# A change to a kernel

A Trainium2 kernel in Tile for eight cores. Each change is traced through the code before it is run; then its result is given, and at the end why.

## The inputs

From the reference program:

~~~python
D_MODEL = 2048
BATCH = 1
SEQ = 512
DEPTH = 1
HEAD_DIM = 128
ATTN_HEADS = 8
ATTN_KV_HEADS = 2
ATTN_WIDTH = ATTN_HEADS * HEAD_DIM
KV_WIDTH = ATTN_KV_HEADS * HEAD_DIM
DN_HEADS = 8
DN_KEY_DIM = 128
DN_VAL_DIM = 128
DN_KEY_WIDTH = DN_HEADS * DN_KEY_DIM
DN_VAL_WIDTH = DN_HEADS * DN_VAL_DIM
MIX_WIDTH = ATTN_WIDTH + DN_VAL_WIDTH
N_DIR = 2
DN_QKV_WIDTH = 2 * DN_KEY_WIDTH + DN_VAL_WIDTH
IN_WIDTH = ATTN_WIDTH + 2 * KV_WIDTH + DN_QKV_WIDTH + DN_VAL_WIDTH + 2 * N_DIR * DN_HEADS
SHORT_CONV = 3
FFN_CONV = 3
D_FF = 5632
GRID_W = 64
ROPE_THETA = 10000.0
Q_BLOCK = 128
DN_CHUNK = 64
NORM_EPS = 1e-6
N_MOD = 6
kernel_name = "hymba_axial_gqa_gated_deltanet_convffn_adaln"
_drawn_inputs = setup_float32
def setup_float32(seed: int = 0) -> dict:
    key = jax.random.key(0)
    ks = jax.random.split(key, 17)
    f32 = jnp.float32
    nrm = lambda k_, shape, s: jax.random.normal(k_, shape, f32) * s
    x = jax.random.normal(ks[0], (BATCH, SEQ, D_MODEL), f32)
    c = jax.random.normal(ks[1], (BATCH, D_MODEL), f32)
    w_ada = nrm(ks[2], (DEPTH, D_MODEL, N_MOD * D_MODEL), D_MODEL ** -0.5)
    b_ada = nrm(ks[3], (DEPTH, N_MOD * D_MODEL), 0.02)
    w_in = nrm(ks[4], (DEPTH, D_MODEL, IN_WIDTH), D_MODEL ** -0.5)
    attn_q_norm = 1.0 + nrm(ks[5], (DEPTH, HEAD_DIM), 0.02)
    attn_k_norm = 1.0 + nrm(ks[6], (DEPTH, HEAD_DIM), 0.02)
    dn_conv_w = nrm(ks[7], (DEPTH, SHORT_CONV, DN_QKV_WIDTH), SHORT_CONV ** -0.5)
    dn_A_log = jnp.log(jax.random.uniform(ks[8], (DEPTH, N_DIR, DN_HEADS), f32, 1.0, 16.0))
    dt = jnp.exp(jax.random.uniform(ks[9], (DEPTH, N_DIR, DN_HEADS), f32,
                                    float(np.log(1e-3)), float(np.log(1e-1))))
    dn_dt_bias = dt + jnp.log(-jnp.expm1(-dt))
    dn_norm_w = 1.0 + nrm(ks[10], (DEPTH, DN_VAL_DIM), 0.02)
    w_out = nrm(ks[11], (DEPTH, MIX_WIDTH, D_MODEL), MIX_WIDTH ** -0.5)
    w_up = nrm(ks[12], (DEPTH, D_MODEL, 2 * D_FF), D_MODEL ** -0.5)
    w_ffn_conv = nrm(ks[13], (DEPTH, FFN_CONV, 2 * D_FF), FFN_CONV ** -0.5)
    b_ffn_conv = nrm(ks[14], (DEPTH, 2 * D_FF), 0.02)
    w_down = nrm(ks[15], (DEPTH, D_FF, D_MODEL), D_FF ** -0.5)
    final_norm = 1.0 + nrm(ks[16], (D_MODEL,), 0.02)
    return {"x": x, "c": c, "w_ada": w_ada, "b_ada": b_ada, "w_in": w_in,
            "attn_q_norm": attn_q_norm, "attn_k_norm": attn_k_norm, "dn_conv_w": dn_conv_w,
            "dn_A_log": dn_A_log, "dn_dt_bias": dn_dt_bias, "dn_norm_w": dn_norm_w,
            "w_out": w_out, "w_up": w_up, "w_ffn_conv": w_ffn_conv, "b_ffn_conv": b_ffn_conv,
            "w_down": w_down, "final_norm": final_norm}
def setup_float32(seed=0):
    import zlib
    import numpy as np
    out = dict(_drawn_inputs(seed))
    spreads = {}
    factors = {'attn_q_norm': 8.0,
     'attn_k_norm': 8.0,
     'dn_norm_w': 7.012,
     'b_ffn_conv': 4.912,
     'final_norm': 2.906}
    for name, (base, spread) in spreads.items():
        noise = np.random.default_rng([zlib.crc32(name.encode()), seed]).standard_normal(out[name].shape)
        drawn = base * np.exp(spread * noise) if base else spread * noise
        out[name] = __import__('jax').numpy.asarray(drawn.astype(out[name].dtype))
    for name, factor in factors.items():
        out[name] = (out[name] * factor).astype(out[name].dtype)
    return out
def setup_inputs():
    return {k: jnp.asarray(v).astype(jnp.bfloat16) for k, v in setup_float32(0).items()}
~~~

## The kernel

This version passes the check below.

~~~python
import math
import ml_dtypes
import numpy as np
import concourse.bass as bass
from concourse import mybir
AF = mybir.ActivationFunctionType
ALU = mybir.AluOpType
BF = mybir.dt.bfloat16
F32 = mybir.dt.float32
MUL, ADD, SUB, MAX, MIN = ALU.mult, ALU.add, ALU.subtract, ALU.max, ALU.min
P = 128
S = 512
D = 2048
KT = 16
EPS = 1e-6
HD = 128
FW = 704
AW = 1024
KVW = 256
HOFF = KT * 2 * 704 * 2
KB = 1024
UPSEG = ((0, 704, 0), (640, 704, 704), (0, 640, 768))
def upcol(i):
    return i * P if i < 5 else (768 + (i - 5) * P if i < 10 else 640)
def input_shard_spec():
    return {"w_down": (None, ("core_a", "core_b", "hbm"), None)}
def _consts():
    i = np.arange(P)
    k, j = i[:, None], i[None, :]
    blk = 16
    kb, jb = k // blk, j // blk
    c = {}
    c["ident"] = (k == j)
    c["ones"] = np.ones((P, P))
    c["cmF"] = (k > j)
    c["cmB"] = (k < j)
    c["triF"] = (k <= j)
    c["triB"] = (k >= j)
    c["negF"] = np.where(k > j, -30000.0, 0.0)
    c["negB"] = np.where(k < j, -30000.0, 0.0)
    c["bdF"] = (kb == jb) & (k < j)
    c["bdB"] = (kb == jb) & (k > j)
    c["obF"] = kb < jb
    c["obB"] = kb > jb
    rot = np.zeros((P, P))
    for base in (0, 64):
        for a in range(32):
            rot[base + 32 + a, base + a] = -1.0
            rot[base + a, base + 32 + a] = 1.0
    c["rot"] = rot
    c["bsum"] = (k % 16) == (j % 16)
    names = list(c)
    arr = np.concatenate([np.asarray(c[n], np.float32) for n in names], axis=1)
    pos = np.arange(S)
    inv = 10000.0 ** (-np.arange(0, 64, 2, dtype=np.float32) / 64.0)
    ar = (pos // 64).astype(np.float32)[:, None] * inv
    ac = (pos % 64).astype(np.float32)[:, None] * inv
    cosT = np.concatenate([np.cos(ar), np.cos(ar), np.cos(ac), np.cos(ac)], 1).T
    sinT = np.concatenate([np.sin(ar), np.sin(ar), np.sin(ac), np.sin(ac)], 1).T
    sel = np.zeros((P, 2, 32), np.float32)
    for s_ in range(8):
        for q in range(16):
            for e in range(2):
                sel[s_ * 16 + q, e, e * 16 + q] = 1.0
    arr = np.concatenate([arr, sel.reshape(P, 64), cosT, sinT], axis=1)
    return names, arr.astype(ml_dtypes.bfloat16)
M2K = {"P1": "w1", "Q1": "w2", "OT": "w4", "G1": "w5", "N": "w0", "NT": "w1", "H1": "w2", "NT2": "w3", "N2": "w5",
       "HH": "x0", "zv": "x1", "nw": "x2", "qdec": "x3", "Aq": "x4", "kdec": "x5",
       "Q2": "x6", "P2": "x7", "Q4": "x8", "P4": "x9", "G2": "x10", "Q8": "x11", "G4": "x12", "G8": "x13",
       "EB1": "x8", "EQ1": "x9", "EOT": "x10", "H2": "x6", "NT4": "x7",
       "ET": "x14", "zk": "x15", "keg": "x16", "ktv": "x17"}
M2K = {k: (v[0], int(v[1:])) for k, v in M2K.items()}
WOFF = {"dk": 84, "dq": 88, "dv": 92, "av": 96, "ak": 100, "aq": 104, "dz": 108, "gt": 112}
SILU, LNEXP = "silu_and_others", "natural_log_exp_and_others"
def kernel(tc, ins, outs):
    nc = tc.nc
    ctx_pools = []
    def pool(name, bufs=1, psum=False):
        g = tc.psum_pool(name=name, bufs=bufs) if psum else tc.sbuf_pool(name=name, bufs=bufs)
        p = g.__enter__()
        ctx_pools.append(g)
        return p
    pid = nc.sync.partition_id()
    vpid = nc.vector.partition_id()
    cst = pool("cst")
    M = pool("M")
    wk = pool("wk")
    psA = pool("psA", 3, True)
    psB = pool("psB", 3, True)
    psH = pool("psH", 1, True)
    psO = pool("psO", 1, True)
    dn = pool("dn")
    PS = {"mm": psA, "t": psB, "h": psH, "o": psO}
    def mt_(name, shape, off, dt=BF):
        return M.tile(shape, dt, name=name, offset=int(off * KB))
    def mm(out, lhsT, rhs, start=True, stop=True):
        return nc.tensor.matmul(out, lhsT, rhs, start=start, stop=stop)
    NOSYNC = mybir.DependencyInfo(mybir.DependencyClass.NoSync, mybir.DependencyReason.DATA)
    table = {"cur": None, "pre": None, "since": []}
    def use_table(need):
        if table["cur"] == need:
            return
        p = nc.scalar.preload_act_table_set(need)
        for i in table["since"]:
            tc.add_manual_dep(p.ins, i.ins.name, NOSYNC, reason="act table order")
        if table["pre"] is not None:
            tc.add_manual_dep(p.ins, table["pre"].ins.name, NOSYNC, reason="act table order")
        table.update(cur=need, pre=p, since=[])
    def act(out, in_, f, **kw):
        need = {AF.Silu: SILU, AF.Exp: LNEXP, AF.Ln: LNEXP}.get(f)
        if need:
            use_table(need)
        i = nc.scalar.activation(out, in_, f, **kw)
        if need:
            tc.add_manual_dep(i.ins, table["pre"].ins.name, NOSYNC, reason="act table order")
            table["since"].append(i)
        return i
    def after(i, *prev):
        for p in prev:
            tc.add_manual_dep(i.ins, p.ins.name, NOSYNC, reason="queue order")
        return i
    def warm(n, rhs, tag, *prev):
        ps = bankf(tag)
        for _ in range(n):
            i = after(mm(ps[:], ident, rhs), *prev)
        return i
    lastld = [None]
    def load(out, in_):
        i = nc.sync.dma_start(out=out, in_=in_)
        if lastld[0] is not None:
            tc.add_manual_dep(i.ins, lastld[0].ins.name, NOSYNC, reason="load order")
        lastld[0] = i
        return i
    def bankf(tag="mm"):
        return PS[tag].tile([P, S], F32, name=tag, tag=tag)
    def bankh(tag="t"):
        return PS[tag].tile([P, 1024], BF, name=tag, tag=tag)
    V = nc.vector
    G = nc.gpsimd
    flip = [0]
    def evac(out, in_):
        flip[0] ^= 1
        if flip[0]:
            V.tensor_copy(out, in_)
        else:
            act(out, in_, AF.Copy)
    use_table(SILU)
    names, arr = _consts()
    NCONST = arr.shape[1]
    cdram = nc.inline_tensor(arr, name="kconsts")
    ctile = cst.tile([P, len(names) * P + 64], BF, name="ctile")
    C = {n: ctile[:, i * P:(i + 1) * P] for i, n in enumerate(names)}
    o0 = len(names) * P
    sel = ctile[:, o0:o0 + 64].rearrange("p (j m) -> p j m", j=2)
    o1 = o0 + 64
    rope = mt_("rope", [P, 2 * S], 74)
    cosT, sinT = rope[:, 0:S], rope[:, S:2 * S]
    identt = cst.tile([P, P], BF, name="identt")
    ident = identt[:]
    bs16 = C["bsum"][:, 0:16]
    GRP = [list(range(8))]
    modr = cst.tile([32, P], F32, name="modr")
    mod2r = cst.tile([64, P], F32, name="mod2r")
    kvall = mt_("kvall", [P, 8, 2 * P], 76)
    x_in = ins["x"]
    crow = cst.tile([KT, P], BF, name="crow")
    load(crow[:], ins["c"][0].rearrange("(k p) -> k p", p=P))
    nc.scalar.dma_start(out=identt[:], in_=cdram[:, 0:P])
    badaR = cst.tile([6, 256], BF, name="badaR")
    xt = mt_("xt", [P, 4, D], 121)
    for t in range(3):
        load(xt[:, t, :], x_in[0, t * P:(t + 1) * P, :])
        if t == 0:
            load(badaR[:], ins["b_ada"][0].rearrange("(j r c) -> j r c", j=6, r=8)[:, bass.ds(pid, 1), :].squeeze(1))
    wada_v = ins["w_ada"][0].rearrange("(k p) (j r c) -> p k j r c", p=P, j=6, r=8)
    ada_t = {}
    def load_ada(j, off):
        ada_t[j] = mt_(f"ada{j}", [P, KT, 256], off)
        load(ada_t[j][:], wada_v[:, :, j, bass.ds(pid, 1), :].squeeze(2))
    load_ada(1, 137)
    load_ada(0, 145)
    load(xt[:, 3, :], x_in[0, 3 * P:4 * P, :])
    win = ins["w_in"][0].rearrange("(k p) c -> p k c", p=P)
    QKV0 = AW + 2 * KVW
    Z0 = QKV0 + 3072
    G0 = Z0 + 1024
    wq = {}
    def load_w(name, base, idx, n=P, after=None):
        t = mt_("w_" + name, [P, KT, n], WOFF[name])
        if after is not None:
            V.tensor_copy(t[0:1, 0, 0:1], after)
        load(t[:], win[:, :, bass.ds(idx * n + base, n)] if idx is not None else win[:, :, base:base + n])
        wq[name] = t
    load_w("gt", G0, None, 32)
    rowsT = cst.tile([P, P], BF, name="rowsT")
    V.memset(rowsT[:], 0.0)
    load(rowsT[0:9, :], ins["dn_conv_w"][0].rearrange("t (a h c) -> (t a) h c", a=3, h=8)[:, bass.ds(pid, 1), :].squeeze(1))
    load(rowsT[9:10, :], ins["attn_q_norm"][0:1, :])
    load(rowsT[10:11, :], ins["attn_k_norm"][0:1, :])
    dtb = cst.tile([P, 16], BF, name="dtb")
    load(dtb[:], ins["dn_dt_bias"].rearrange("a b c -> a (b c)").to_broadcast([P, 16]))
    alog = cst.tile([P, 16], BF, name="alog")
    load(alog[:], ins["dn_A_log"].rearrange("a b c -> a (b c)").to_broadcast([P, 16]))
    identf = cst.tile([P, P], F32, name="identf")
    V.tensor_copy(identf[:], ident)
    cc_g = tc.collective(replica_groups=GRP, shared_outs=[modr[:], kvall[:], mod2r[:]], sems=3)
    cc = cc_g.__enter__()
    def allgather(cc, dst, src, pat, sem, acq):
        inc = cc.remote_dma_broadcast_einops(dst, src, remote_sem=sem, repeat=pat)
        cc.wait_inc(sem, inc, acquire=[acq])
    def alltoall(cc, dst, src, pat, sem, acq):
        inc = cc.remote_dma_broadcast_einops(dst, src, remote_sem=sem, rearrange=pat)
        cc.wait_inc(sem, inc, acquire=[acq])
    pt = bankh()
    nc.tensor.transpose(pt[:, 0:KT], crow[:], ident[0:KT, 0:KT])
    cT = cst.tile([P, KT], BF, name="cT")
    act(cT[:], pt[:, 0:KT], AF.Silu)
    use_table(LNEXP)
    def mod_send(js, nm, recv, sem, tag):
        n = len(js) * 2
        m = cst.tile([P, n], F32, name=nm)
        ps = PS[tag].tile([P, n], F32, name=tag, tag=tag)
        for a, j in enumerate(js):
            for t in range(2):
                for k in range(KT):
                    mm(ps[:, a * 2 + t:a * 2 + t + 1], ada_t[j][:, k, t * P:(t + 1) * P], cT[:, k:k + 1], k == 0, k == KT - 1)
        for a, j in enumerate(js):
            V.tensor_tensor(m[:, a * 2:a * 2 + 2], ps[:, a * 2:a * 2 + 2], bview[:, j, :], ADD)
        ps = PS[tag].tile([n, P], F32, name=tag, tag=tag)
        last = nc.tensor.transpose(ps[:], m[:], identf[:])
        mt = cst.tile([n, P], F32, name=nm + "t")
        V.tensor_copy(mt[:], ps[:])
        allgather(cc, recv[:], mt[:], "R f p -> S (R f) p", sem, recv[:])
        return mt, last
    def mod_recv(n, recv, tag):
        ps = PS[tag].tile([P, 8, n], F32, name=tag, tag=tag)
        nc.tensor.transpose(ps[:].rearrange("p r f -> p (r f)"), recv[:], identf[0:8 * n, 0:8 * n])
        return ps
    ss = cst.tile([P, 8], F32, name="ss")
    rx = cst.tile([P, 4], F32, name="rx")
    hn1 = mt_("hn1", [P, KT, S], 0)
    HX = 1152
    def x_norm(t):
        junk = mt_("junk", [P, D], 24)
        act(junk[:, 0:HX], xt[:, t, 0:HX], AF.Square, accum_out=ss[:, 2 * t:2 * t + 1])
        junk2 = mt_("junk2", [P, D], 28)
        V.scalar_tensor_tensor(junk2[:, HX:D], xt[:, t, HX:D], 1.0, xt[:, t, HX:D], MUL, MUL, accum_out=ss[:, 2 * t + 1:2 * t + 2])
        V.tensor_tensor(rx[:, t:t + 1], ss[:, 2 * t:2 * t + 1], ss[:, 2 * t + 1:2 * t + 2], ADD)
        act(rx[:, t:t + 1], rx[:, t:t + 1], AF.Ln, scale=1.0 / D, bias=epsc(nc, cst, EPS))
        act(rx[:, t:t + 1], rx[:, t:t + 1], AF.Exp, scale=-0.5)
        V.tensor_scalar(xt[:, t, :], xt[:, t, :], rx[:, t:t + 1], None, MUL)
        for k2 in range(2):
            pt = bankh("mm")
            for u in range(8):
                k = k2 * 8 + u
                i = nc.tensor.transpose(pt[:, u * P:(u + 1) * P], xt[:, t, k * P:(k + 1) * P], ident)
                if t == 3:
                    after(i, wlast)
            evac(hn1[:, k2 * 8:k2 * 8 + 8, t * P:(t + 1) * P], pt[:].rearrange("p (u c) -> p u c", u=8))
    for t in range(3):
        x_norm(t)
    pt = bankh()
    nc.tensor.transpose(pt[:, 0:6], badaR[:, 0:128], ident[0:6, 0:6])
    nc.tensor.transpose(pt[:, 6:12], badaR[:, 128:256], ident[0:6, 0:6])
    badaT = cst.tile([P, 12], F32, name="badaT")
    V.tensor_copy(badaT[:], pt[:, 0:12])
    bview = badaT[:].rearrange("p (t j) -> p j t", t=2)
    mod1t, mlast = mod_send([1, 0], "mod1", modr, cc.sems[0], "h")
    wlast = warm(6, xt[:, 0, 0:S], "o", mlast)
    x_norm(3)
    hold = mod1t[0:1, 0:1]
    load_w("dk", QKV0 + 1024, pid, after=hold)
    load(ctile[:], cdram[:, 0:o1])
    load_w("dq", QKV0, pid)
    load_w("dv", QKV0 + 2048, pid)
    kvh = pid // 4
    load_w("ak", AW, kvh)
    load_w("av", AW + KVW, kvh)
    ropek = mt_("ropek", [P, 2 * P], 30)
    load(ropek[:, 0:P], cdram[:, bass.ds((pid % 4) * P + o1, P)])
    load(ropek[:, P:2 * P], cdram[:, bass.ds((pid % 4) * P + o1 + S, P)])
    load(rope[:], cdram[:, o1:o1 + 2 * S])
    load_w("aq", 0, pid)
    load_w("dz", Z0, pid)
    nwb = cst.tile([P, P], BF, name="nwb")
    load(nwb[:], ins["dn_norm_w"][0:1, :].to_broadcast([P, P]))
    load_ada(2, 60)
    wout = mt_("wout", [P, 2, D], 113)
    load(wout[:], ins["w_out"][0].rearrange("(u r p) c -> p u r c", u=2, r=8)[:, :, bass.ds(pid, 1), :].squeeze(2))
    xown = mt_("xown", [64, D], 80)
    xv = x_in[0].rearrange("(t r q) c -> t r q c", t=4, r=8)
    for t in range(4):
        load(xown[t * 16:(t + 1) * 16, :], xv[t, bass.ds(pid, 1), :, :].squeeze(0))
    load_ada(4, 36)
    load_ada(3, 44)
    load_ada(5, 52)
    modp = mod_recv(4, modr, "h")
    sc1 = cst.tile([P, KT], F32, name="sc1")
    sh1 = cst.tile([P, KT], F32, name="sh1")
    V.tensor_scalar(sc1[:].rearrange("p (r t) -> p r t", t=2), modp[:, :, 0:2], 1.0, None, ADD)
    V.tensor_copy(sh1[:].rearrange("p (r t) -> p r t", t=2), modp[:, :, 2:4])
    for k in range(KT):
        if k % 3 == 1:
            act(hn1[:, k, :], hn1[:, k, :], AF.Identity, scale=sc1[:, k:k + 1], bias=sh1[:, k:k + 1])
        else:
            V.tensor_scalar(hn1[:, k, :], hn1[:, k, :], sc1[:, k:k + 1], sh1[:, k:k + 1], MUL, ADD)
    pt = bankh()
    nc.tensor.transpose(pt[:, 0:P], rowsT[:], ident)
    vec = cst.tile([P, 12], F32, name="vec")
    V.tensor_copy(vec[:], pt[:, 0:12])
    pj = {}
    def proj(n):
        pj[n] = bankf()
        for k in range(KT):
            mm(pj[n][:], wq[n][:, k, :], hn1[:, k, :], k == 0, k == KT - 1)
    def proj_tok(n, tag="mm"):
        pp = bankf(tag)
        for t in range(4):
            for k in range(KT):
                mm(pp[:, t * P:(t + 1) * P], hn1[:, k, t * P:(t + 1) * P], wq[n][:, k, :], k == 0, k == KT - 1)
        return pp
    pg = PS["h"].tile([P, 4, 32], F32, name="h", tag="h")
    for t in range(4):
        for k in range(KT):
            mm(pg[:, t, :], hn1[:, k, t * P:(t + 1) * P], wq["gt"][:, k, :], k == 0, k == KT - 1)
    proj("dk")
    y = mt_("gy", [P, 4, 32], 19, F32)
    V.tensor_scalar(y[:, :, 0:16], pg[:, :, 0:16], -1.0, None, MUL)
    V.tensor_tensor(y[:, :, 16:32], pg[:, :, 16:32], dtb[:].unsqueeze(1).to_broadcast([P, 4, 16]), ADD)
    ya = mt_("gya", [P, 4, 32], 19.5, F32)
    V.scalar_tensor_tensor(ya[:], y[:], -1.0, y[:], MUL, MAX)
    expA = dn.tile([P, 16], F32, name="expA")
    act(expA[:], alog[:], AF.Exp)
    act(ya[:], ya[:], AF.Exp, scale=-1.0)
    act(ya[:], ya[:], AF.Ln, bias=1.0)
    V.scalar_tensor_tensor(y[:], y[:], 0.0, ya[:], MAX, ADD)
    bg = mt_("bg", [P, 2, 4, 16], 20, F32)
    act(bg[:, 0], y[:, :, 0:16], AF.Exp, scale=-1.0)
    V.scalar_tensor_tensor(bg[:, 1], y[:, :, 16:32], -1.0, expA[:].unsqueeze(1).to_broadcast([P, 4, 16]), MUL, MUL)
    beta = dn.tile([P, 2, 4], F32, name="beta")
    gb = dn.tile([P, 2, 4], BF, name="gb")
    for d in range(2):
        V.tensor_copy(gb[:, d, :].unsqueeze(2), bg[:, 1, :, bass.ds(vpid + d * 8, 1)])
        V.tensor_copy(beta[:, d, :].unsqueeze(2), bg[:, 0, :, bass.ds(vpid + d * 8, 1)])
    gbf = dn.tile([P, 2, 4], F32, name="gbf")
    V.tensor_copy(gbf[:], gb[:])
    def conv_silu(a, n):
        cdg = mt_("cdg", [P, 3, P], {"dk": 22.5, "dq": 23.25, "dv": 32}[n])
        for i in range(3):
            V.tensor_scalar(cdg[:, i, :], ident, vec[:, i * 3 + a:i * 3 + a + 1], None, MUL)
        xc = wk.tile([P, S], BF, name="xc", tag="xg", bufs=2)
        if n == "dk":
            V.tensor_copy(xc[:], pj[n][:])
        else:
            act(xc[:], pj[n][:], AF.Copy)
        pc_ = bankf()
        mm(pc_[:], cdg[:, 1, :], xc[:], True, False)
        mm(pc_[:, 1:S], cdg[:, 0, :], xc[:, 0:S - 1], False, False)
        mm(pc_[:, 0:S - 1], cdg[:, 2, :], xc[:, 1:S], False, True)
        o = mt_("sl_" + n, [P, S], 16 + a)
        act(o[:], pc_[:], AF.Silu)
        return o
    def l2n(src, name, off, cadd, tag="t"):
        sq = wk.tile([P, S], BF, name="sq", tag="sq", bufs=2)
        V.tensor_tensor(sq[:], src[:], src[:], MUL)
        pn = bankf(tag)
        mm(pn[:], C["ones"], sq[:])
        rr = wk.tile([P, S], F32, name="rr", tag="ctmp", bufs=3)
        act(rr[:], pn[:], AF.Ln, bias=epsc(nc, cst, EPS))
        rb = wk.tile([P, S], BF, name="rb", tag="rb", bufs=2)
        act(rb[:], rr[:], AF.Exp, scale=-0.5, bias=epsc(nc, cst, cadd))
        o = mt_(name, [P, S], off)
        V.tensor_tensor(o[:], src[:], rb[:], MUL)
        return o
    def m2k(nm):
        where, slot = M2K[nm]
        return mt_(nm, [P, 2, 4, P], {"w": 84, "x": 121}[where] + slot * 2)
    DIRS = ("F", "B")
    OTHER = ("B", "F")
    slk = conv_silu(1, "dk")
    kn = l2n(slk, "kn", 90, 0.0)
    pc = PS["h"].tile([P, 16], F32, name="h", tag="h")
    mm(pc[:, 0:4], C["triF"], gb[:, 0, :])
    mm(pc[:, 4:8], C["triB"], gb[:, 1, :])
    mm(pc[:, 8:16], C["ones"], gb[:].rearrange("p d n -> p (d n)"))
    gct = dn.tile([P, 16], F32, name="gct")
    V.tensor_copy(gct[:], pc[:])
    dif = dn.tile([P, 8], F32, name="dif")
    V.tensor_tensor(dif[:], gct[:, 8:16], gct[:, 0:8], SUB)
    egc = dn.tile([P, 24], F32, name="egc")
    act(egc[:, 0:16], gct[:], AF.Exp)
    act(egc[:, 16:24], dif[:], AF.Exp)
    ET = m2k("ET")
    egr = []
    for d in range(2):
        tg = mt_("tg", [P, 4, P], 133 + 2 * d)
        for n in range(4):
            V.tensor_scalar(tg[:, n, :], C["tri" + DIRS[d]], gbf[:, d, n:n + 1], None, MUL)
        tgf = tg[:].rearrange("p n c -> p (n c)")
        pe = bankf("h")
        mm(pe[:], C["cm" + DIRS[d]], tgf, True, False)
        mm(pe[:].rearrange("p (n c) -> p n c", n=4), ident, C["neg" + DIRS[d]].unsqueeze(1).to_broadcast([P, 4, P]), False, True)
        act(ET[:, d].rearrange("p n c -> p (n c)"), pe[:], AF.Exp)
        pe = bankf("o")
        mm(pe[:], C["ones"], tgf)
        e = mt_(f"egr{d}", [P, S], 20.5 + d)
        act(e[:], pe[:], AF.Exp)
        egr.append(e)
    EB1, EQ1, EOT = m2k("EB1"), m2k("EQ1"), m2k("EOT")
    ETb = m2k("G8")
    for d in range(2):
        for n in range(4):
            V.tensor_scalar(ETb[:, d, n, :], ET[:, d, n, :], beta[:, d, n:n + 1], None, MUL)
    pt = bankh("h")
    for d in range(2):
        for n in range(4):
            o = (d * 4 + n) * P
            nc.tensor.transpose(pt[:, o:o + P], ETb[:, d, n, :], ident)
    ptv = pt[:].rearrange("p (d n c) -> p d n c", d=2, n=4)
    for d in range(2):
        bdm = C["bd" + DIRS[d]].unsqueeze(1).to_broadcast([P, 4, P])
        bdt = C["bd" + OTHER[d]].unsqueeze(1).to_broadcast([P, 4, P])
        obt = C["ob" + OTHER[d]].unsqueeze(1).to_broadcast([P, 4, P])
        V.tensor_tensor(EB1[:, d], ETb[:, d], bdm, MUL)
        V.tensor_tensor(EQ1[:, d], ptv[:, d], bdt, MUL)
        V.tensor_tensor(EOT[:, d], ptv[:, d], obt, MUL)
    kk = bankf("t")
    for n in range(4):
        c = slice(n * P, (n + 1) * P)
        mm(kk[:, c], kn[:, c], kn[:, c])
    kkb = wk.tile([P, S], BF, name="kkb", tag="xg", bufs=2)
    act(kkb[:], kk[:], AF.Copy)
    kk4 = kkb[:].rearrange("p (n c) -> p n c", n=4)
    P1, Q1, OT, G1 = m2k("P1"), m2k("Q1"), m2k("OT"), m2k("G1")
    idb = ident.unsqueeze(1).to_broadcast([P, 4, P])
    for d in range(2):
        V.tensor_tensor(P1[:, d], kk4, EB1[:, d], MUL)
        V.tensor_tensor(Q1[:, d], kk4, EQ1[:, d], MUL)
    for d in range(2):
        V.tensor_tensor(G1[:, d], idb, P1[:, d], SUB)
        V.tensor_tensor(OT[:, d], kk4, EOT[:, d], MUL)
    def prod(dst, L, Rr, add=None):
        for d in range(2):
            ps = bankf("t")
            if add is not None and d == 1:
                mm(ps[:], ident, add[:, d].rearrange("p n c -> p (n c)"), True, False)
            for n in range(4):
                mm(ps[:, n * P:(n + 1) * P], L[:, d, n, :], Rr(n) if callable(Rr) else Rr[:, d, n, :], add is None or d == 0, (n == 3) if add is not None and d == 1 else True)
            o = dst[:, d].rearrange("p n c -> p (n c)")
            if d == 0 and add is not None:
                V.tensor_tensor(o, ps[:], add[:, d].rearrange("p n c -> p (n c)"), ADD)
            elif d == 0:
                V.tensor_copy(o, ps[:])
            else:
                act(o, ps[:], AF.Copy)
        return dst
    ktv = mt_("ktv", [P, 8, P], 155)
    keg, kdec = m2k("keg"), m2k("kdec")
    Q2 = prod(m2k("Q2"), P1, Q1)
    P2 = prod(m2k("P2"), Q1, P1)
    pt = bankh("h")
    for n in range(4):
        nc.tensor.transpose(pt[:, n * P:(n + 1) * P], kn[:, n * P:(n + 1) * P], ident)
    V.tensor_copy(ktv[:, 0:4, :].rearrange("p n c -> p (n c)"), pt[:, 0:S])
    for d in range(2):
        for n in range(4):
            V.tensor_scalar(keg[:, d, n, :], ktv[:, n, :], egc[:, d * 4 + n:d * 4 + n + 1], None, MUL)
            G.tensor_scalar(kdec[:, d, n, :], ktv[:, n, :], egc[:, 16 + d * 4 + n:16 + d * 4 + n + 1], None, MUL)
    Q4 = prod(m2k("Q4"), P2, Q2)
    P4 = prod(m2k("P4"), Q2, P2)
    G2 = prod(m2k("G2"), Q2, G1, add=G1)
    Q8 = prod(m2k("Q8"), P4, Q4)
    G4 = prod(m2k("G4"), Q4, G2, add=G2)
    G8 = prod(m2k("G8"), Q8, G4, add=G4)
    NN = prod(m2k("N"), OT, G8)
    NT = prod(m2k("NT"), G8, OT)
    H1 = m2k("H1")
    for d in range(2):
        V.tensor_tensor(H1[:, d], idb, NN[:, d], SUB)
    NT2 = prod(m2k("NT2"), NN, NT)
    N2 = prod(m2k("N2"), NT, NN)
    H2 = prod(m2k("H2"), NT2, H1, add=H1)
    NT4 = prod(m2k("NT4"), N2, NT2)
    HH = prod(m2k("HH"), NT4, H2, add=H2)
    proj("dq")
    proj("dv")
    slq = conv_silu(0, "dq")
    slv = conv_silu(2, "dv")
    qn = l2n(slq, "qn", 33, math.log(128 ** -0.5), "h")
    pt = bankh("h")
    for n in range(4):
        nc.tensor.transpose(pt[:, n * P:(n + 1) * P], slv[:, n * P:(n + 1) * P], ident)
    V.tensor_copy(ktv[:, 4:8, :].rearrange("p n c -> p (n c)"), pt[:, 0:S])
    qk = bankf("h")
    for n in range(4):
        c = slice(n * P, (n + 1) * P)
        mm(qk[:, c], kn[:, c], qn[:, c])
    Aq = m2k("Aq")
    qdec = m2k("qdec")[:].rearrange("p d n c -> p d (n c)")
    for d in range(2):
        V.tensor_tensor(Aq[:, d].rearrange("p n c -> p (n c)"), qk[:], ET[:, d].rearrange("p n c -> p (n c)"), MUL)
        G.tensor_tensor(qdec[:, d], qn[:], egr[d][:], MUL)
    def norm_rope(pp, n, gi, cos, sin, out):
        sq = wk.tile([P, S], BF, name="sq", tag="sq", bufs=2)
        act(sq[:, 0:n], pp, AF.Square)
        xg = wk.tile([P, S], BF, name="xg", tag="xg", bufs=2)
        V.tensor_scalar(xg[:, 0:n], pp, vec[:, gi:gi + 1], None, MUL)
        pn = bankf()
        mm(pn[:, 0:n], C["ones"], sq[:, 0:n])
        rr = wk.tile([P, S], F32, name="rr", tag="ctmp", bufs=3)
        act(rr[:, 0:n], pn[:, 0:n], AF.Ln, scale=1.0 / HD, bias=epsc(nc, cst, EPS))
        rb = wk.tile([P, S], BF, name="rb", tag="rb", bufs=2)
        act(rb[:, 0:n], rr[:, 0:n], AF.Exp, scale=-0.5)
        pr = bankf()
        mm(pr[:, 0:n], C["rot"], xg[:, 0:n])
        t1 = wk.tile([P, S], BF, name="t1", tag="t1", bufs=2)
        V.tensor_tensor(t1[:, 0:n], pr[:, 0:n], sin, MUL)
        t2 = wk.tile([P, S], BF, name="t2", tag="rb", bufs=2)
        G.tensor_tensor(t2[:, 0:n], xg[:, 0:n], cos, MUL)
        V.tensor_tensor(t1[:, 0:n], t1[:, 0:n], t2[:, 0:n], ADD)
        V.tensor_tensor(out, t1[:, 0:n], rb[:, 0:n], MUL)
    hn1q = mt_("hn1q", [P, KT, P], 24)
    V.tensor_copy(hn1q[:], hn1[:, :, bass.ds((vpid % 4) * P, P)])
    pkv = PS["mm"].tile([P, 2 * P], F32, name="mm", tag="mm")
    for k in range(KT):
        mm(pkv[:, 0:P], wq["ak"][:, k, :], hn1q[:, k, :], k == 0, k == KT - 1)
    for k in range(KT):
        mm(pkv[:, P:2 * P], hn1q[:, k, :], wq["av"][:, k, :], k == 0, k == KT - 1)
    kvs = cst.tile([P, 2 * P], BF, name="kvs")
    act(kvs[:, P:2 * P], pkv[:, P:2 * P], AF.Copy)
    norm_rope(pkv[:, 0:P], P, 10, ropek[:, 0:P], ropek[:, P:2 * P], kvs[:, 0:P])
    allgather(cc, kvall[:], kvs[:], "R p f -> S p R f", cc.sems[1], kvall[:])
    zv = prod(m2k("zv"), G8, lambda n: ktv[:, 4 + n, :])
    zk = prod(m2k("zk"), G8, keg)
    nw = m2k("nw")
    for d in range(2):
        ps = bankf("t")
        for n in range(4):
            mm(ps[:, n * P:(n + 1) * P], zk[:, d, n, :], HH[:, d, n, :])
        o = nw[:, d].rearrange("p n c -> p (n c)")
        if d == 0:
            V.tensor_scalar(o, ps[:], -1.0, None, MUL)
        else:
            act(o, ps[:], AF.Copy, scale=-1.0)
    ro = {n: mt_("ro_" + n, [P, S], o) for n, o in (("ak", 68), ("aq", 69))}
    av = dn.tile([P, 4, P], BF, name="av")
    cpk = V.tensor_copy(ro["ak"][:].rearrange("p (r c) -> p r c", r=4), kvall[:, bass.ds((vpid // 4) * 4, 4), 0:P])
    cpv = V.tensor_copy(av[:], kvall[:, bass.ds((vpid // 4) * 4, 4), P:2 * P])
    oF = bankf("o")
    st = [None, None]
    stb = [None, None]
    for step in range(4):
        for d in range(2):
            n = step if d == 0 else 3 - step
            c = slice(n * P, (n + 1) * P)
            pv = PS["t"].tile([P, P], F32, name="t", tag="t")
            mm(pv[:], HH[:, d, n, :], zv[:, d, n, :], True, step == 0)
            if step > 0:
                mm(pv[:], nw[:, d, n, :], stb[d][:], False, True)
            vn = dn.tile([P, P], BF, name="vn", tag=f"vn{d}", bufs=2)
            vi = V.tensor_scalar(vn[:], pv[:], beta[:, d, n:n + 1], None, MUL)
            if step == 1 and d == 1:
                after(vi, cpk, cpv)
            if step < 3:
                pss = PS["t"].tile([P, P], F32, name="t", tag="t")
                mm(pss[:], kdec[:, d, n, :], vn[:])
                nst = dn.tile([P, P], F32, name="st", tag=f"st{d}", bufs=2)
                nsb = dn.tile([P, P], BF, name="stb", tag=f"stb{d}", bufs=2)
                if step == 0:
                    V.tensor_copy(nsb[:], pss[:])
                    act(nst[:], pss[:], AF.Copy)
                else:
                    gl = egc[:, 8 + d * 4 + n:8 + d * 4 + n + 1]
                    V.scalar_tensor_tensor(nsb[:], st[d][:], gl, pss[:], MUL, ADD)
                    if step < 2:
                        V.scalar_tensor_tensor(nst[:], st[d][:], gl, pss[:], MUL, ADD)
            if step > 0:
                mm(oF[:, c], qdec[:, d, c], stb[d][:], False, False)
            mm(oF[:, c], Aq[:, d, n, :], vn[:], step == 0 and d == 0, step == 3 and d == 1)
            if step < 3:
                st[d], stb[d] = nst, nsb
    wu_v = ins["w_up"][0].rearrange("(k p) (u r c) -> p k u r c", p=P, u=2, r=8)
    KA = 7
    wupA = mt_("wupA", [P, KA, 2 * FW], 16)
    V.tensor_copy(wupA[0:1, 0, 0:1], kvs[0:1, 0:1])
    for lo, hi, o in UPSEG:
        load(wupA[:, :, o:o + hi - lo], wu_v[:, 0:KA, 0 if o == 0 else 1, bass.ds(pid, 1), lo:hi].squeeze(2))
    ffR = cst.tile([4, 2 * FW], BF, name="ffR")
    wfc = ins["w_ffn_conv"][0].rearrange("t (u r c) -> t u r c", u=2, r=8)
    bfc = ins["b_ffn_conv"].rearrange("o (u r c) -> o u r c", u=2, r=8)
    for lo, hi, o in UPSEG:
        u = 0 if o == 0 else 1
        load(ffR[0:3, o:o + hi - lo], wfc[:, u, bass.ds(pid, 1), lo:hi].squeeze(1))
        load(ffR[3:4, o:o + hi - lo], bfc[:, u, bass.ds(pid, 1), lo:hi].squeeze(1))
    fnb = cst.tile([32, 1024], BF, name="fnb")
    fnv = ins["final_norm"].rearrange("(e o c) -> e o c", e=2, o=1)
    for e in range(2):
        load(fnb[e * 16:(e + 1) * 16, :], fnv[e].to_broadcast([16, 1024]))
    proj("aq")
    norm_rope(pj["aq"][:], S, 9, cosT, sinT, ro["aq"][:])
    mod2t, _ = mod_send([2, 4, 3, 5], "mod2", mod2r, cc.sems[2], "h")
    cc_g.__exit__(None, None, None)
    Pm = mt_("Pm", [P, 4, S], 70)
    mx = dn.tile([P, 4], F32, name="mx")
    sm = dn.tile([P, 4], F32, name="sm")
    scl = HD ** -0.5
    for t in range(4):
        ps = bankf()
        mm(ps[:], ro["aq"][:, t * P:(t + 1) * P], ro["ak"][:])
        V.reduce_max(mx[:, t:t + 1], ps[:], axis=mybir.AxisListType.X)
        V.tensor_scalar(mx[:, t:t + 1], mx[:, t:t + 1], -scl, None, MUL)
        act(Pm[:, t, :], ps[:], AF.Exp, scale=scl, bias=mx[:, t:t + 1], accum_out=sm[:, t:t + 1])
        V.reciprocal(sm[:, t:t + 1], sm[:, t:t + 1])
        V.tensor_scalar(Pm[:, t, :], Pm[:, t, :], sm[:, t:t + 1], None, MUL)
    so = dn.tile([P, 4], F32, name="so")
    for t in range(4):
        sq = wk.tile([P, P], BF, name="sqo", tag="sqo", bufs=2)
        act(sq[:], oF[:, t * P:(t + 1) * P], AF.Square, accum_out=so[:, t:t + 1])
    act(so[:], so[:], AF.Ln, scale=1.0 / HD, bias=epsc(nc, cst, EPS))
    act(so[:], so[:], AF.Exp, scale=-0.5)
    mod2p = mod_recv(8, mod2r, "h")
    m2 = cst.tile([P, 4, KT], F32, name="m2")
    V.tensor_copy(m2[:].rearrange("p a (r t) -> p a r t", t=2), mod2p[:].rearrange("p r (a t) -> p a r t", a=4))
    V.tensor_scalar(m2[:, 1, :], m2[:, 1, :], 1.0, None, ADD)
    gt1, sc2, sh2, gt2 = [m2[:, a, :] for a in range(4)]
    def row_bcast(dst, col, tag, after):
        for q in range(4):
            ps = bankf(tag)
            for u in range(4):
                m = q * 4 + u
                b_ = mm(ps[:, u * P:(u + 1) * P], col[:, m:m + 1].to_broadcast([P, P]), ident)
                tc.add_manual_dep(b_.ins, after.ins.name, NOSYNC, reason="after the exchanges")
            act(dst[:, q * S:(q + 1) * S], ps[:], AF.Copy)
    pz = proj_tok("dz", "t")
    zc = wk.tile([P, S], F32, name="zc", tag="ctmp", bufs=3)
    V.tensor_scalar(zc[:], pz[:], -40.0, None, MAX)
    zs = dn.tile([P, 4, P], BF, name="zs")
    V.tensor_tensor(zs[:], pz[:].rearrange("p (t c) -> p t c", t=4), nwb[:].unsqueeze(1).to_broadcast([P, 4, P]), MUL)
    act(zc[:], zc[:], AF.Exp, scale=-1.0)
    act(zc[:], zc[:], AF.Ln, bias=1.0)
    zg = wk.tile([P, S], BF, name="zg", tag="rb", bufs=2)
    act(zg[:], zc[:], AF.Exp, scale=-1.0)
    V.tensor_tensor(zs[:].rearrange("p t c -> p (t c)"), zs[:].rearrange("p t c -> p (t c)"), zg[:], MUL)
    PT = mt_("PT", [P, 4, S], 74)
    for k2 in range(2):
        pt = bankh("mm")
        for u in range(2):
            kb = k2 * 2 + u
            for t in range(4):
                nc.tensor.transpose(pt[:, u * S + t * P:u * S + (t + 1) * P], Pm[:, t, kb * P:(kb + 1) * P], ident)
        evac(PT[:, k2 * 2:k2 * 2 + 2, :].rearrange("p a b -> p (a b)"), pt[:])
    po = bankf()
    for kb in range(4):
        mm(po[:], av[:, kb, :], PT[:, kb, :], kb == 0, kb == 3)
    mixT = [cst.tile([P, S], BF, name=f"mixT{i}") for i in range(2)]
    V.tensor_copy(mixT[0][:], po[:])
    mixo = dn.tile([P, 4, P], BF, name="mixo")
    pt = bankh("t")
    for t in range(4):
        V.scalar_tensor_tensor(mixo[:, t, :], oF[:, t * P:(t + 1) * P], so[:, t:t + 1], zs[:, t, :], MUL, MUL)
        nc.tensor.transpose(pt[:, t * P:(t + 1) * P], mixo[:, t, :], ident)
    V.tensor_copy(mixT[1][:], pt[:, 0:S])
    hT = cst.tile([P, KT, 64], F32, name="hT")
    pt = bankh("h")
    for m in range(KT):
        nc.tensor.transpose(pt[:, m * 64:(m + 1) * 64], xown[:, m * P:(m + 1) * P], ident[0:64, 0:64])
    V.tensor_copy(hT[:].rearrange("p m t -> p (m t)"), pt[:])
    ffc = cst.tile([P, 11, 4], F32, name="ffc")
    pt = PS["mm"].tile([P, 11, 4], BF, name="mm", tag="mm")
    for i in range(11):
        nc.tensor.transpose(pt[:, i, :], ffR[:, upcol(i):upcol(i) + P], ident[0:4, 0:4])
    V.tensor_copy(ffc[:], pt[:])
    wupB = mt_("wupB", [P, KT - KA, 2 * FW], 16 + KA * 2.75)
    V.tensor_copy(wupB[0:1, 0, 0:1], mod2t[0:1, 0:1])
    for lo, hi, o in UPSEG:
        load(wupB[:, :, o:o + hi - lo], wu_v[:, KA:KT, 0 if o == 0 else 1, bass.ds(pid, 1), lo:hi].squeeze(2))
    finO = [mt_(f"finO{t}", [P, D], 84 + 4 * t) for t in range(4)]
    hnr = mt_("hnr", [P, 4, 8, KT, 16], 0)
    with tc.collective(replica_groups=GRP, shared_outs=[*[f[:] for f in finO], hnr[:]], sems=8) as cc:
        def out_tile(t):
            dpo = mt_("dpoO", [P, D], 60 + 4 * t)
            for q in range(4):
                ps = bankf(("mm", "t")[q % 2])
                for i in range(2):
                    mm(ps[:], mixT[i][:, t * P:(t + 1) * P], wout[:, i, q * S:(q + 1) * S], i == 0, i == 1)
                evac(dpo[:, q * S:(q + 1) * S], ps[:])
            alltoall(cc, finO[t][:], dpo[:], "R (S q) c -> S (R q) c", cc.sems[t], finO[t][:])
        def out_reduce(t):
            ph = PS["mm"].tile([P, KT, 16], F32, name="mm", tag="mm")
            for m in range(KT):
                i0 = mm(ph[:, m, :], finO[t][:, m * P:(m + 1) * P], bs16)
            hv = hT[:, :, t * 16:(t + 1) * 16]
            hg = mt_("hg", [P, KT, 16], 141 + t, F32)
            V.tensor_tensor(hg[:], ph[:], gt1.unsqueeze(2).to_broadcast([P, KT, 16]), MUL)
            i3 = V.tensor_tensor(hv, hv, hg[:], ADD)
            hsq = mt_("hsq", [P, KT, 16], 133 + t)
            hs = mt_("hs", [P, KT, 16], 137 + t, F32)
            i1 = act(hsq[:], hv, AF.Square)
            i2 = G.tensor_tensor(hs[:], hv, sc2.unsqueeze(2).to_broadcast([P, KT, 16]), MUL)
            return hsq, hs, (i0, i1, i3)
        def norm2(t, hsq, hs, own, nxt):
            pn = PS["h"].tile([P, 16], F32, name="h", tag="h")
            for m in range(KT):
                after(mm(pn[:], C["ones"], hsq[:, m, :], m == 0, m == KT - 1), nxt[0])
            rh = wk.tile([P, 16], F32, name="rh", tag="rh", bufs=2)
            act(rh[:], pn[:], AF.Ln, scale=1.0 / D, bias=epsc(nc, cst, EPS))
            act(rh[:], rh[:], AF.Exp, scale=-0.5)
            after(V.tensor_tensor(hs[:], hs[:], rh[:].unsqueeze(1).to_broadcast([P, KT, 16]), MUL), nxt[2])
            hn2 = mt_("hn2", [P, KT, 16], 82 + 0.5 * t)
            V.tensor_tensor(hn2[:], hs[:], sh2.unsqueeze(2).to_broadcast([P, KT, 16]), ADD)
            allgather(cc, hnr[:, t].rearrange("p r k q -> p r (k q)"), hn2[:].rearrange("p k q -> p (k q)"), "R p f -> S p R f", cc.sems[4 + t], hnr[:, t])
        for t in range(4):
            out_tile(t)
        r = [out_reduce(0), out_reduce(1)]
        norm2(0, *r[0], r[1][2])
        r.append(out_reduce(2))
        norm2(1, *r[1], r[2][2])
        r.append(out_reduce(3))
        norm2(2, *r[2], r[3][2])
        norm2(3, *r[3], r[3][2])
    wdn = mt_("wdn", [P, 6, D], 60)
    load(wdn[:, 0:5, :], ins["w_down"][0][0:640, :].rearrange("(k p) c -> p k c", p=P))
    load(wdn[0:64, 5, :], ins["w_down"][0][640:704, :])
    G.memset(wdn[64:128, 5, :], 0.0)
    hb = mt_("hb", [P, 4, 8, 2, 16], 127)
    hT5 = hT[:].rearrange("p (e m) (t q) -> p t m e q", e=2, t=4)
    gT = mt_("gT", [P, 6, S], 121)
    G.memset(gT[64:128, 5, :], 0.0)
    tagc = [0]
    TAGS = ("mm", "mm", "mm", "t", "t", "t", "o", "h")
    def nbank():
        tg_ = TAGS[tagc[0] % 8]
        tagc[0] += 1
        return bankf(tg_)
    def up_k(ps, i, k):
        o = ps[:].rearrange("p (t r q) -> p t r q", t=4, r=8)
        w = wupA[:, k] if k < KA else wupB[:, k - KA]
        mm(o, w[:, upcol(i):upcol(i) + P], hnr[:, :, :, k, :], k == 0, k == KT - 1)
    def conv_tile(ps, i):
        w = [ffc[:, i, a:a + 1] for a in range(4)]
        tmp = wk.tile([P, S], F32, name="ctmp", tag="ctmp", bufs=3)
        act(tmp[:], ps[:], AF.Identity, scale=w[1], bias=w[3])
        V.scalar_tensor_tensor(tmp[:, 1:S], ps[:, 0:S - 1], w[0], tmp[:, 1:S], MUL, ADD)
        V.scalar_tensor_tensor(tmp[:, 0:S - 1], ps[:, 1:S], w[2], tmp[:, 0:S - 1], MUL, ADD)
        return tmp
    ups = {}
    first = (0, 5, 10, 1)
    for i in first:
        ups[i] = bankf("o" if i == 1 else "t")
    for t in range(4):
        for i in first:
            for k in range(KT):
                w = wupA[:, k] if k < KA else wupB[:, k - KA]
                fm = mm(ups[i][:, t * P:(t + 1) * P].rearrange("p (r q) -> p r q", r=8), w[:, upcol(i):upcol(i) + P], hnr[:, t, :, k, :], k == 0 and t == 0, k == KT - 1 and t == 3)
    for t in range(4):
        hc = G.tensor_copy(hb[:, t], hT5[:, t])
        tc.add_manual_dep(hc.ins, fm.ins.name, NOSYNC, reason="after the exchanges")
    gt2h = cst.tile([P, KT], BF, name="gt2h")
    V.tensor_copy(gt2h[:], gt2)
    gt2b = cst.tile([P, D], BF, name="gt2b")
    row_bcast(gt2b, gt2h, "h", fm)
    def up_tile(i):
        if i not in ups:
            ups[i] = nbank()
            for k in range(KT):
                up_k(ups[i], i, k)
        return ups[i]
    for i in (0, 10, 1, 2, 3, 4):
        if i == 10:
            tl = conv_tile(up_tile(10), 10)
            sg = wk.tile([P, S], BF, name="sg", tag="sq", bufs=2)
            act(sg[0:64, :], tl[0:64, :], AF.Silu)
            V.tensor_tensor(gT[0:64, 5, :], sg[0:64, :], tl[64:128, :], MUL)
            continue
        tg_ = conv_tile(up_tile(i), i)
        sg = wk.tile([P, S], BF, name="sg", tag="sq", bufs=2)
        act(sg[:], tg_[:], AF.Silu)
        tv_ = conv_tile(up_tile(5 + i), 5 + i)
        V.tensor_tensor(gT[:, i, :], sg[:], tv_[:], MUL)
    use_table(LNEXP)
    for k in (0, 5, 1, 2, 3, 4):
        V.tensor_tensor(wdn[:, k, :], wdn[:, k, :], gt2b[:], MUL)
    fin = [mt_(f"fin{t}", [P, D], 96 + 4 * t) for t in range(4)]
    gat = [mt_(f"gat{t}", [32, 8, 1024], (16, 32, 0, 141)[t]) for t in range(4)]
    with tc.collective(replica_groups=GRP, shared_outs=[*[f[:] for f in fin], *[g_[:] for g_ in gat]], sems=8) as cc:
        def down(t):
            dpo = mt_("dpo", [P, D], 133 + (t % 2) * 4)
            pss = [bankf(("mm", "t", "mm", "t")[q]) for q in range(4)]
            korder = (0, 5, 1, 2, 3, 4)
            for q in range(4):
                for j, k in enumerate(korder):
                    mm(pss[q][:], gT[:, k, t * P:(t + 1) * P], wdn[:, k, q * S:(q + 1) * S], j == 0, j == 5)
                evac(dpo[:, q * S:(q + 1) * S], pss[q][:])
            alltoall(cc, fin[t][:], dpo[:], "R (S q) c -> S (R q) c", cc.sems[t], fin[t][:])
        def finish(t):
            s1 = wk.tile([32, 2], F32, name="s1", tag="s1", bufs=2)
            prs = []
            for u in range(2):
                htag = "mm" if t == 3 else ("h", "o")[u]
                pr = PS[htag].tile([32, S], F32, name=htag, tag=htag)
                prs.append(pr)
                for m in range(4):
                    mm(pr[:, m * P:(m + 1) * P], hb[:, t, u * 4 + m].rearrange("p e q -> p (e q)"), ident, m == 0, False)
                for e in range(2):
                    mm(pr[:], sel[:, e, :], fin[t][:, e * 1024 + u * S:e * 1024 + (u + 1) * S], False, e == 1)
                jk = wk.tile([32, S], BF, name="jk", tag="sq", bufs=2)
                act(jk[:], pr[:], AF.Square, accum_out=s1[:, u:u + 1])
            sb = wk.tile([32, 4], BF, name="sb", tag="sb", bufs=2)
            V.tensor_copy(sb[:, 0:2], s1[:])
            V.tensor_tensor(sb[:, 2:4], s1[:], sb[:, 0:2], SUB)
            p1 = PS["t"].tile([32, 1], F32, name="t", tag="t")
            for u in range(4):
                mm(p1[:], C["bsum"][0:32, 0:32], sb[:, u:u + 1], u == 0, u == 3)
            r1 = wk.tile([32, 1], F32, name="r1", tag="r1", bufs=2)
            act(r1[:], p1[:], AF.Ln, scale=1.0 / D, bias=epsc(nc, cst, EPS)[0:32, :])
            act(r1[:], r1[:], AF.Exp, scale=-0.5)
            ob = mt_("ob", [32, 1024], 129 + (t % 2) * 2)
            for u in range(2):
                V.scalar_tensor_tensor(ob[:, u * S:(u + 1) * S], prs[u][:], r1[:], fnb[:, u * S:(u + 1) * S], MUL, MUL)
            return ob
        def gather(t, ob):
            gt = gat[t][:]
            allgather(cc, gt, ob[:], "R p f -> S p R f", cc.sems[4 + t], gt)
            ov = outs[0][0, t * P:(t + 1) * P, :].rearrange("(r q) (e c) -> e q r c", r=8, e=2)
            for e in range(2):
                eng = nc.sync if e == 0 else nc.scalar
                eng.dma_start(out=ov[e], in_=gat[t][e * 16:(e + 1) * 16])
        down(0)
        down(1)
        gather(0, finish(0))
        down(2)
        gather(1, finish(1))
        down(3)
        gather(2, finish(2))
        gather(3, finish(3))
    for g in reversed(ctx_pools):
        g.__exit__(None, None, None)
_EPS = {}
def epsc(nc, cst, val):
    key = (id(nc), val)
    if key not in _EPS:
        t = cst.tile([P, 1], F32, name=f"eps{len(_EPS)}")
        nc.vector.memset(t[:], val)
        _EPS[key] = t
    return _EPS[key][:]
~~~

## The check

Each version is built for the chip and then run in the instruction-level simulator with its race detector on. The run must end, and the outputs must be finite and agree with the reference within bounds. A version can fail by a data race, a semaphore race, a deadlock, NaN or inf, wrong values, a read of memory that it has not written, or a refusal by the build. The simulator fills memory that was never written with NaN and refuses most reads of bytes that still belong to an earlier tile. Tile gives a tile its slot at its first write; tiles of one tag take their slots in the order in which the code first writes them, while other ready work may be reordered; a deadlock over slots is found when the kernel is built.

## Change 1, to the kernel above

~~~diff
--- before.py
+++ after.py
@@ -232,9 +232,10 @@
         V.tensor_copy(mt[:], ps[:])
         allgather(cc, recv[:], mt[:], "R f p -> S (R f) p", sem, recv[:])
         return mt, last
+    wl = [None]
     def mod_recv(n, recv, tag):
         ps = PS[tag].tile([P, 8, n], F32, name=tag, tag=tag)
-        nc.tensor.transpose(ps[:].rearrange("p r f -> p (r f)"), recv[:], identf[0:8 * n, 0:8 * n])
+        wl[0] = nc.tensor.transpose(ps[:].rearrange("p r f -> p (r f)"), recv[:], identf[0:8 * n, 0:8 * n])
         return ps
     ss = cst.tile([P, 8], F32, name="ss")
     rx = cst.tile([P, 4], F32, name="rx")
@@ -243,7 +244,7 @@
     def x_norm(t):
         junk = mt_("junk", [P, D], 24)
         act(junk[:, 0:HX], xt[:, t, 0:HX], AF.Square, accum_out=ss[:, 2 * t:2 * t + 1])
-        junk2 = mt_("junk2", [P, D], 28)
+        junk2 = mt_("junk2", [P, D], 32)
         V.scalar_tensor_tensor(junk2[:, HX:D], xt[:, t, HX:D], 1.0, xt[:, t, HX:D], MUL, MUL, accum_out=ss[:, 2 * t + 1:2 * t + 2])
         V.tensor_tensor(rx[:, t:t + 1], ss[:, 2 * t:2 * t + 1], ss[:, 2 * t + 1:2 * t + 2], ADD)
         act(rx[:, t:t + 1], rx[:, t:t + 1], AF.Ln, scale=1.0 / D, bias=epsc(nc, cst, EPS))
@@ -254,9 +255,18 @@
             for u in range(8):
                 k = k2 * 8 + u
                 i = nc.tensor.transpose(pt[:, u * P:(u + 1) * P], xt[:, t, k * P:(k + 1) * P], ident)
-                if t == 3:
-                    after(i, wlast)
-            evac(hn1[:, k2 * 8:k2 * 8 + 8, t * P:(t + 1) * P], pt[:].rearrange("p (u c) -> p u c", u=8))
+                after(i, wl[0] if t == 3 else w0)
+            if t < 3:
+                evac(hn1[:, k2 * 8:k2 * 8 + 8, t * P:(t + 1) * P], pt[:].rearrange("p (u c) -> p u c", u=8))
+            else:
+                for u in range(8):
+                    k = k2 * 8 + u
+                    o = hn1[:, k, t * P:(t + 1) * P]
+                    if u % 5 in (1, 3):
+                        act(o, pt[:, u * P:(u + 1) * P], AF.Identity, scale=sc1[:, k:k + 1], bias=sh1[:, k:k + 1])
+                    else:
+                        V.tensor_scalar(o, pt[:, u * P:(u + 1) * P], sc1[:, k:k + 1], sh1[:, k:k + 1], MUL, ADD)
+    w0 = warm(12, xt[:, 0, 0:S], "o")
     for t in range(3):
         x_norm(t)
     pt = bankh()
@@ -266,8 +276,6 @@
     V.tensor_copy(badaT[:], pt[:, 0:12])
     bview = badaT[:].rearrange("p (t j) -> p j t", t=2)
     mod1t, mlast = mod_send([1, 0], "mod1", modr, cc.sems[0], "h")
-    wlast = warm(6, xt[:, 0, 0:S], "o", mlast)
-    x_norm(3)
     hold = mod1t[0:1, 0:1]
     load_w("dk", QKV0 + 1024, pid, after=hold)
     load(ctile[:], cdram[:, 0:o1])
@@ -299,11 +307,14 @@
     sh1 = cst.tile([P, KT], F32, name="sh1")
     V.tensor_scalar(sc1[:].rearrange("p (r t) -> p r t", t=2), modp[:, :, 0:2], 1.0, None, ADD)
     V.tensor_copy(sh1[:].rearrange("p (r t) -> p r t", t=2), modp[:, :, 2:4])
+    warm(4, xt[:, 0, 0:S], "o", mlast)
     for k in range(KT):
+        o = hn1[:, k, 0:3 * P]
         if k % 3 == 1:
-            act(hn1[:, k, :], hn1[:, k, :], AF.Identity, scale=sc1[:, k:k + 1], bias=sh1[:, k:k + 1])
+            act(o, o, AF.Identity, scale=sc1[:, k:k + 1], bias=sh1[:, k:k + 1])
         else:
-            V.tensor_scalar(hn1[:, k, :], hn1[:, k, :], sc1[:, k:k + 1], sh1[:, k:k + 1], MUL, ADD)
+            V.tensor_scalar(o, o, sc1[:, k:k + 1], sh1[:, k:k + 1], MUL, ADD)
+    x_norm(3)
     pt = bankh()
     nc.tensor.transpose(pt[:, 0:P], rowsT[:], ident)
     vec = cst.tile([P, 12], F32, name="vec")
~~~

### Trace

1. The diff, hunk by hunk.
   - `wl = [None]`; `mod_recv` stores its transpose in `wl[0]`.
   - `junk2` moves from offset 28 to 32 in pool `M`.
   - In `x_norm`, transposes follow `w0` for t < 3 and `wl[0]` for t = 3. The evacuation at t = 3 becomes eight ACT or Vector operations per bank, carrying `sc1` and `sh1`.
   - `w0 = warm(12, ..., "o")` is added before the three `x_norm` calls.
   - `wlast = warm(6, ...)` and the early `x_norm(3)` go.
   - `warm(4, ..., "o", mlast)` is added, the modulation loop narrows to columns 0 to 383, and `x_norm(3)` follows it.

2. Names first. Is `w0`, `sc1`, `sh1` or `wl[0]` read before assignment? `w0` is assigned just above `for t in range(3):`. `x_norm(3)` is called after `modp = mod_recv(4, modr, "h")`, which sets `wl[0]`, and after `V.tensor_scalar(sc1...)` and `V.tensor_copy(sh1...)`. The only reader of `wlast` was the removed `after(i, wlast)`. `mlast` still comes from `mod_send`. The `after` parameter of `load_w` shadows only inside that function. Every name is bound when used.

3. Addresses. `junk` is 2048 bf16 = 4 KiB, at 24 to 28; `junk2` is now at 32 to 36, written from element 1152, so bytes 34.25 to 36 KiB. Between the old and the new place of `x_norm(3)` these tiles are first written: `ropek` 30 to 30.5, `rope` 74 to 76, the projection weights 84 to 112, `ada2` 60 to 68, `wout` 113 to 121, `xown` 80 to 84, `ada4` 36 to 44, `ada3` 44 to 52, `ada5` 52 to 60. Does any meet 24 to 28 or 32 to 36? `ada4` begins exactly at 36 and `ropek` ends at 30.5, so none does. At the old offset 28 to 32, `junk2` at t = 3 would have covered the live `ropek`, which is read later in `norm_rope(pkv...)`; the move to 32 clears it.

4. The input must survive until the later call. `xt` is 4 x 4 KiB at 121 to 137. `wout` ends at 121 and `ada1` starts at 137. The x-slots of `M2K` that cover `xt` (`ET`, `G8`, `EB1` and so on) are written after `conv_silu`, thus after `x_norm(3)` in the code, and are ordered by tile release. `xt[:, 3, :]` is loaded before `load_w("gt", ...)`. Row 3 is still intact.

5. Later tenants of 32 to 36: `cdg` for "dv" at 32, `qn` at 33, and `wupA` at 16 to 35.25 (7 x 2.75 = 19.25 KiB). All are first written after the new `x_norm(3)`, and `junk2` has no reader beyond its own instruction, so each simply waits for a release that comes.

6. Coverage of `hn1`, by trips. For t = 0 the bank of k2 = 0 goes to `hn1[:, 0:8, 0:128]`, and t = 2 with k2 = 1 goes to `hn1[:, 8:16, 256:384]`. The loop then modulates `hn1[:, k, 0:384]` for k = 0, 1, ..., 15 in place. At t = 3, k2 = 0, u = 0 Vector writes `hn1[:, 0, 384:512]` from `pt[:, 0:128]` with `sc1[:, 0:1]`; k2 = 0, u = 3 is ACT with k = 3; the last, k2 = 1, u = 7 (7 % 5 = 2), is Vector with k = 15. Together 512 columns of 16 rows are written once normalised and once modulated. Are columns 384 to 511 modulated twice or not at all? The slice `0:3 * P` excludes them and the evacuation applies scale and shift once. The intermediate bf16 rounding disappears there, which only moves values toward exact.

7. ACT and Vector now both read one bank: u = 1, 3 and 6 on ACT, the other five on Vector. The Trainium skill's PSUM page says two engines reading one bank and quadrant together collide, reads against reads included. Is anything ordering them? Both read the same tile `pt`, and Tile serialises a same-bank pair of two engines within a tensor. The suspicion ends at that tracker, which costs time rather than correctness.

8. Operand legality. Both engines may read bf16 from PSUM at element-aligned starts; `u * P` is 256 bytes apart. `sc1` and `sh1` are F32 `[P, 1]` slices in SBUF, equal dtypes for the two pointer scalars. Output is bf16 in SBUF. `AF.Identity` was already used with those scalars in the old loop.

9. PSUM tags. "o" has one buffer: first the 12-matmul warm tile, then the 4-matmul one, then `pe = bankf("o")`. No later instruction reads a warm tile, so each frees after its last matmul. "h" order stays `mod_send` twice, `modp`, `pg`. "mm" has three buffers: six banks for t = 0 to 2, then two for t = 3, then `proj("dk")`. By then the earlier six are evacuated by copies that need nothing from other cores.

10. Could the new edges form a cycle? `w0` needs `identt` and the load of `xt[:, 0, :]`; the in-place scaling of `xt[:, 0, :]` waits for `w0` as a write after a read, and the transposes follow both. `w0` needs none of them. `x_norm(3)` follows `wl[0]`, which needs `modr` from all cores. Does any core's `mod_send` need `x_norm(3)`? It reads `ada_t`, `cT`, `bview` and `identf` only. `mlast` precedes the second warm. The load chain waits on `hold`, from `mod1t`, and on no part of `x_norm(3)`. All edges point to earlier work.

11. Removed block: the early `wlast` only ordered PE work. Would PE transposes read stale `xt[:, 3, :]` without it? Their data dependence on the in-place `V.tensor_scalar` is tracked by Tile, and the manual edges are `NOSYNC` additions. The `modr` read keeps its `cc.wait_inc(..., acquire=[recv[:]])` unchanged.

12. Activation tables: `use_table(LNEXP)` precedes `x_norm(0)`. Between there and the new `x_norm(3)` only Square, Copy, Identity, Ln and Exp run, so `cur` stays `LNEXP`; the first Silu afterwards is in `conv_silu`. The two `evac` calls that vanish toggle `flip` an even number of times, leaving later parity the same.

13. Weighing. No fault was met in names, addresses, coverage, slots or ordering. The riskiest new access is the mixed ACT and Vector reading of one `pt` bank at t = 3, closed by Tile's same-bank ordering within a tensor; next is `junk2`, closed by offset 32 lying between `ropek` and `ada4`. The forecast is that the version passes.

Verdict before the run: it passes the check (chance of passing: 91 in 100).

### Result

The version passed the check.

## Why change 1 passed

A near version deadlocked:

~~~text
concourse.bass_interp.DeadlockException: Deadlock detected!
Tile junk2_411 (needed by I-412, InstTensorScalarPtr from kernel.py::248) is waiting for a slot of tag 'offset=28672 bytes=4096 bufs=1 align_bytes=32' of pool 'M' (bufs=1); live tiles on the bytes of that tag's free slots: ropek_357.
If tiles on the same bytes must be live at the same time, give one of them other bytes, for example with offset= or a larger ring window.
Core 0, ins I-413, InstTensorTensor from kernel.py::249 deadlocked waiting for instruction I-412, InstTensorScalarPtr from kernel.py::248 to complete in instruction I-413
[cut]
~~~

From that version to this one:

~~~diff
--- before.py
+++ after.py
@@ -245,5 +245,5 @@
         junk = mt_("junk", [P, D], 24)
         act(junk[:, 0:HX], xt[:, t, 0:HX], AF.Square, accum_out=ss[:, 2 * t:2 * t + 1])
-        junk2 = mt_("junk2", [P, D], 28)
+        junk2 = mt_("junk2", [P, D], 32)
         V.scalar_tensor_tensor(junk2[:, HX:D], xt[:, t, HX:D], 1.0, xt[:, t, HX:D], MUL, MUL, accum_out=ss[:, 2 * t + 1:2 * t + 2])
         V.tensor_tensor(rx[:, t:t + 1], ss[:, 2 * t:2 * t + 1], ss[:, 2 * t + 1:2 * t + 2], ADD)
~~~

The change moves `x_norm(3)` from just after `mod_send` to after the modulation loop, so its scratch tiles are now first written after `load(ropek[:, 0:P], ...)`. The easiest break is at those bytes.

`ropek` is [128, 256] bf16, 0.5 KiB at 30 to 30.5. A `junk2` of 4 KiB at 28 spans 28 to 32 and needs those bytes while `ropek` is live. `ropek` is read by `norm_rope(pkv[:, 0:P], P, 10, ropek[:, 0:P], ...)`, whose `pkv` comes from `hn1q`, a copy of `hn1` that `x_norm(3)` must finish. So `junk2` waits for a release that lies behind its own result.

The near version, differing only in offset 28, shows it: `junk2_411 (needed by I-412 ...)` waits with live tile `ropek_357`, and I-413, the sum into `rx`, waits for I-412. The rule, that tiles on the same bytes cannot both be live, comes from the message.

`junk2 = mt_("junk2", [P, D], 32)` spans 32 to 36, between `ropek`'s end and `ada4` at 36. `junk` at 24 to 28 stays clear. In the kernel before the change, offset 28 was safe because the removed early call ran `x_norm(3)` before `ropek` was loaded. That deadlock yields no program, and the pass settles nothing about the chip.

The trace in hindsight. Step 3 decided it: 28 to 32 meets the live `ropek`, 32 to 36 meets nothing live.

Step 4 is false: "the x-slots of `M2K` that cover `xt` (`ET`, `G8`, `EB1` and so on)". Those start at 149, 147 and 137, beyond `xt` (121 to 137); slots x0 to x7 cover it, such as `HH`, `Q2` and `P2`.

Step 5's list of "Later tenants of 32 to 36" omits `wupB`, from 35.25, and `gat1`, from 32; both are written still later.

Step 6 is false where it says "The intermediate bf16 rounding disappears there". `pt` is a bf16 bank that holds transposed bf16 values, so the old copy into `hn1` rounded nothing, and the rounding of the in-place scaling of `xt` remains.

Step 10 is false: the load chain waits "on no part of `x_norm(3)`". That holds up to `ada5`; the `wupA` loads wait for `kvs`, which needs `hn1q`.

The pass, build and simulator run together, settles the doubts over slots and cycles for this build.

To carry over. When a call that writes fixed-offset scratch moves later, list every tile loaded in between on those bytes and check whether its last reader depends on that call.
